# A change to a kernel

A Trainium2 kernel in raw Bass. Each change is traced through the code before it is run; then its result is given, and at the end why.

## The inputs

From the reference program:

~~~python
D_MODEL = 2048
BATCH = 1
SEQ = 256
DEPTH = 1
DEC_BATCH = 8
DEC_SEQ = 4
PAST_LEN = 1024
PAGE_SIZE = 128
HEAD_DIM = 128
A_GROUPS = ((128, 1), (512, 4), (2048, 16))
A_HPG = 2
A_HEADS = A_HPG * len(A_GROUPS)
A_QBLK = 128
B_HEADS = 4
B_BLOCK = 256
B_TOPK = 3
B_QBLK = 128
C_CHUNK = 128
C_GROUPS = 4
C_GROUP_DIM = 128
C_WIDTH = C_GROUPS * C_GROUP_DIM
D_WINDOWS = (2, 4, 8, 16)
D_GROUP_DIM = 128
D_WIDTH = len(D_WINDOWS) * D_GROUP_DIM
D_STATE = max(D_WINDOWS) - 1
D_FF = 5632
CONV_W = 3
REL_BUCKETS = 32
REL_MAX_EXACT = 16
REL_MAX_DIST = 2048
N_BIAS_HEADS = A_HEADS + B_HEADS
N_BRANCH = 4
EPS = 1e-6
NEG = -1e30
A_W = A_HEADS * HEAD_DIM
A_OUT = A_HPG * HEAD_DIM
B_W = B_HEADS * HEAD_DIM
OFF_AQ = 0
OFF_AK = OFF_AQ + A_W
OFF_AV = OFF_AK + A_W
OFF_BQ = OFF_AV + A_W
OFF_BK = OFF_BQ + B_W
OFF_BV = OFF_BK + B_W
OFF_C = OFF_BV + B_W
OFF_D = OFF_C + 2 * C_WIDTH
OFF_G = OFF_D + D_WIDTH
N_IN = OFF_G + N_BRANCH * D_MODEL
~~~

The reference program's inputs, by name, type and shape:

~~~text
x_prompt: float32 [1, 256, 2048]
x_sample: float32 [8, 4, 2048]
cache_win0: float32 [1, 8, 128, 2, 2, 128]
cache_win1: float32 [1, 8, 512, 2, 2, 128]
cache_win2: float32 [1, 8, 1024, 2, 2, 128]
cache_k: float32 [1, 80, 128, 4, 128]
cache_v: float32 [1, 80, 128, 4, 128]
page_table: int32 [8, 8]
state_pool: float32 [1, 8, 15, 512]
state_conv: float32 [1, 8, 2, 11264]
rel_bias_table: float32 [32, 10]
norm_mix_pre: float32 [1, 2048]
w_in: float32 [1, 2048, 13568]
c_ln_g: float32 [1, 512]
c_ws: float32 [1, 4, 128, 128]
c_bs: float32 [1, 4, 128]
d_w: float32 [1, 4, 128, 128]
d_scale: float32 [1, 512]
p_a: float32 [1, 256, 2048]
p_b: float32 [1, 512, 2048]
p_c: float32 [1, 512, 2048]
p_d: float32 [1, 512, 2048]
w_o: float32 [1, 2048, 2048]
norm_mix_post: float32 [1, 2048]
norm_ffn_pre: float32 [1, 2048]
w_up: float32 [1, 2048, 11264]
conv_w: float32 [1, 3, 11264]
conv_b: float32 [1, 11264]
w_down: float32 [1, 5632, 2048]
norm_ffn_post: float32 [1, 2048]
~~~

## The kernel

This version passes the check below. Parts that the changes do not touch are left out, as marked.

~~~python
from contextlib import ExitStack
import numpy as np
import concourse.bass as bass
from concourse import mybir
F32 = mybir.dt.float32
F32R = mybir.dt.float32r
I32 = mybir.dt.int32
ALU = mybir.AluOpType
ACT = mybir.ActivationFunctionType
AX = mybir.AxisListType
P = 128
D_MODEL, KC = 2048, 16
NP_TOK, NB, NT = 256, 8, 4
NS = NB * NT
TOK = NP_TOK + NS
DILATION = (1, 4, 16)
TAPS = 128
A_HEADS, B_HEADS, HPG = 6, 4, 2
N_HEADS = A_HEADS + B_HEADS
PAST, PAGE, NPG = 1024, 128, 8
WIN_LEN = (128, 512, 1024)
BLOCK_KEYS, N_BLOCKS = 256, 4
D_WIN = (2, 4, 8, 16)
HIST = 15
D_FF = 5632
FC = D_FF // P
SCALE = 128.0 ** -0.5
EPS = 1e-6
NEG = -1e30
Q_A, K_A, V_A, Q_B, K_B, V_B, U_C, V_C, X_D, N_MIX = 0, 6, 12, 18, 22, 26, 30, 34, 38, 42
OFF_G = N_MIX * P
O_CHUNK = (0, 2, 6, 10)
P_CHUNKS = (2, 4, 4, 4)
N_O = 14
SEG = 4
UNIT_COLS = 512
N_RAW, N_SPLIT = 4, 2
U_MIX = 44
U_GATE = U_MIX + 4 * 20
U_FFN = U_GATE + 16
XE = HIST + NP_TOK + NB * (HIST + NT)
XS = HIST + NP_TOK
HW = 2 + NP_TOK + NB * (2 + NT)
HS = 2 + NP_TOK
TAIL = 2 + NB * 2
class Count:
    def __init__(self, sem, known, key):
        self.sem, self.known, self.key = sem, known, key
        self.n, self.round = 0, None
    def step(self, name, by=1):
        self.n += by
        self.known[self.key, name] = (self.n, self.round)
        return by
    def begin(self, loop):
        self.start, self.round = self.n, loop
    def end(self, rounds):
        self.known[self.key, "per", self.round] = self.n - self.start
        self.n = self.start + rounds * (self.n - self.start)
        self.round = None
    def at(self, name, i=None, back=0):
        n, loop = self.known.get((self.key, name), (1, None))
        if loop is None:
            return n
        per = self.known.get((self.key, "per", loop), 0)
        n -= back * per
        assert n >= 0, (self.key, name)
        return n if i is None else i * per + n
def constants():
    def bucket(dist):
        n = np.maximum(dist, 0)
        big = 16 + (np.log(np.maximum(n, 1) / 16) / np.log(128.0) * 16).astype(np.int64)
        return np.where(n < 16, n, np.minimum(big, 31))
    def onehot(dist, ok):
        dist, ok = np.broadcast_arrays(np.asarray(dist), np.asarray(ok))
        rows = np.where(ok, bucket(dist), 32)
        return (rows[None] == np.arange(33).reshape((33,) + (1,) * rows.ndim)).astype(np.float32)
# ... lines 77 to 95 left out
    return {"c_prompt": prompt.reshape(33, 4 * 384), "c_sample": sample, "c_ramp": ramp,
            "c_spread": spread, "c_same": same, "c_rank": np.tile(np.arange(1, 5, dtype=np.float32), (16, 1))}
S_PAST, S_W0 = 0, PAST + 3
S_W1, S_W2 = S_W0 + 131, S_W0 + 259
S_CAUSAL = S_W2 + 64
S_SELF = S_CAUSAL + NT * NB * NS
S_ALL = S_SELF + NT * NB * NS
def build(nc, known, d, o, ctx):
    def sem(name):
        return ctx.enter_context(nc.semaphore(name))
    base = (nc.sbuf_base + 63) // 32 * 32
    CH = TOK * 4
    R_XN = base
    R_Z = R_XN + 2 * KC * CH
    R_RAW = R_Z + 49152
    R_SPLIT = R_RAW + N_RAW * 8192
    R_M = R_SPLIT + 2 * N_SPLIT * 8192
    R_VTOK = R_M + N_O * CH
    R_U = R_VTOK + 2 * 1280 * 4 + 256
    R_SMALL = R_M + 2 * KC * CH
    assert R_U + 10240 <= R_SMALL
    def sb(name, shape, dt, at):
        return nc.alloc_sbuf_tensor_at(name, shape, dt, offset=at)
    small = [R_SMALL]
    def keep(name, shape, dt=F32):
        n = 4
        for s in shape[1:]:
            n *= s
        at = small[0]
        small[0] += (n + 31) // 32 * 32
        return sb(name, shape, dt, at)
    xn_hi = sb("xn_hi", [P, KC, TOK], F32R, R_XN)
    xn_lo = sb("xn_lo", [P, KC, TOK], F32R, R_XN + KC * CH)
    Z = sb("Z", [P, N_MIX, TOK], F32, R_Z)
# ... lines 130 to 135 left out
    oh_prompt = sb("oh_prompt", [33, 4, 384], F32, R_Z + 3 * D_MODEL * 4 + KC * CH)
    x_T = sb("x_T", [P, KC, TOK], F32, R_M)
    prow = sb("prow", [88, 4, P], F32, R_M + KC * CH)
    nrow = sb("nrow", [72, P], F32, R_M + KC * CH + 2048)
    tabx = sb("tabx", [33, N_HEADS, P], F32, R_M + KC * CH + 2560)
    urow = sb("urow", [P, 4, 384], F32, R_U)
    U = sb("U", [P, N_HEADS, 256], F32, R_U)
# ... lines 143 to 148 left out
    dw = sb("dw", [P, 4, P], F32, R_RAW + 28928)
    Lp = sb("Lp", [P, 2, 768], F32, R_SPLIT)
    PTp = sb("PTp", [P, 2, 768], F32, R_SPLIT + 6144)
    k_tok = sb("k_tok", [P, 3, 1280], F32, R_SPLIT + 12288)
    ws_nat = sb("ws_nat", [P, 4, P], F32, R_SPLIT + 27648)
    ws_T = sb("ws_T", [P, 4, P], F32, R_SPLIT + 29696)
    v_tok = sb("v_tok", [P, 2, 1280], F32, R_VTOK)
    O = sb("O", [P, N_O, TOK], F32, R_M)
    oh_sample = sb("oh_sample", [33, S_ALL], F32, R_VTOK)
    QA = 176
    qpad_a = sb("qpad_a", [P, NB, QA], F32, R_VTOK + 13600)
    kv = [sb(f"kv{s}", [P, 4, 512], F32, R_Z + 8192 * s) for s in range(6)]
    bias_b = sb("bias_b", [16, PAST + NB * NS], F32, R_SPLIT)
    bias_a = sb("bias_a", [8, 320 + NB * 96], F32, R_SPLIT + 5120)
    kt_b = sb("kt_b", [P, 2, 512], F32, R_SPLIT + 9472)
    kt_a = sb("kt_a", [P, 4, 512], F32, R_SPLIT + 13568)
    L_b = sb("L_b", [16, PAST + NS], F32, R_SPLIT + 21760)
# ... lines 166 to 183 left out
    H = [sb(f"H{s}", [P, 4, HW], F32, R_M + 4896 * s) for s in range(2)]
# ... lines 185 to 195 left out
    stat = keep("stat", [P, 3, TOK])
    hist_rows = sb("hist_rows", [120, 512], F32, small[0])
    qpad_b = keep("qpad_b", [P, NB, 64])
    v_own = keep("v_own", [NS, 1280])
    z_own = keep("z_own", [P, 30, NS])
    tab = keep("tab", [33, N_HEADS])
    tab_t = keep("tab_t", [33, NT, N_HEADS, NT])
    tab_all = keep("tab_all", [33, N_HEADS, NT])
    pages = keep("pages", [1, NB * NPG], I32)
    ramp = keep("ramp", [P, 64])
    spread = keep("spread", [NT, NS])
    same = keep("same", [NS, NB])
    rank = keep("rank", [16, 4])
    bs = keep("bs", [1, 4, P])
# ... lines 210 to 219 left out
    NORM = {"mix_pre": 0, "mix_post": 16, "ffn_pre": 32, "ffn_post": 48, "c_ln": 64, "d_scale": 68}
    ps = nc.alloc_psum_tensor("ps", [P, 8, 512], F32)
    u_dram = nc.dram_tensor("u_dram", [N_HEADS, P, 384], F32)
    x_dram = nc.dram_tensor("x_dram", [P, KC, TOK], F32)
    def view(t, n_part, off, dims):
        a = t[:]
        return bass.AP(a.tensor, a.offset + off, [[a.ap[0][0], n_part]] + dims)
    pe = Count(sem("pe_done"), known, "pe")
    act = Count(sem("act_done"), known, "act")
    dve = Count(sem("dve_done"), known, "dve")
    pool = Count(sem("pool_done"), known, "pool")
    landed = {k: sem(f"landed_{k}") for k in
              ["prow", "nrow", "tab", "oh_prompt", "x", "u", "x_saved", "hist", "ws", "dw", "small", "pages",
               "oh_sample", "x_back", "crow"]}
    u_stored = [sem(f"u_stored{s}") for s in range(4)]
    w_landed = [sem(f"w_landed{s}") for s in range(N_RAW)]
    kv_landed = [sem(f"kv_landed{s}") for s in range(6)]
    win_landed = [[sem(f"win{w}_{x}_landed") for w in (1, 2, 0)] for x in ("keys", "values")]
    stored = sem("stored")
    copied = sem("copied")
    n_stored = [0]
# ... lines 241 to 243 left out
    q_put = sem("q_put")
# ... lines 245 to 253 left out
    def store(e, dst, src):
        n_stored[0] += 16
        e.dma_start(dst, src).then_inc(stored, 16)
    units = []
    for slot in range(HPG):
# ... lines 259 to 264 left out
    NU = len(units)
    def unit_no(u0, per, i, j):
        if isinstance(i, int):
            return u0 + per * i + j, (u0 + per * i + j) // N_RAW, j % N_RAW, j % N_SPLIT
        return i * per + (u0 + j), i * (per // N_RAW) + (u0 + j) // N_RAW, j % N_RAW, j % N_SPLIT
    def ffn_unit(i, j):
        if isinstance(i, int) and i == 0:
            return unit_no(U_FFN, 12, 0, j)
        return unit_no(U_FFN - 4, 12, i, j)
    def sample_steps(i, last):
        def name(x):
            return ("last", x) if last else x
        def at(count, x, back=0):
            if not last:
                return count.at(x, i, back=back)
            return count.at(x, NB - 2) if back else count.at(("last", x))
        return name, at
    @block.sync
    def _(sp):
        sp.dma_start(x_nat[:, 0:2, :], d["x_prompt"][0].rearrange("(m p) c -> p m c", p=P)).then_inc(landed["x"], 16)
        sp.dma_start(x_nat[0:NS, 2, :], d["x_sample"].rearrange("n t c -> (n t) c")).then_inc(landed["x"], 16)
        def load(no, src):
            u, _, slot, _ = no
            if not isinstance(u, int) or u >= N_RAW:
                need = u - (N_RAW - 1)
                if not isinstance(need, int):
                    need = sp.snap(sp.to_reg(need))
                    sp.wait_ge(landed["x"], 32)
                sp.wait_ge(lo_ready, need)
            sp.dma_start(w_raw[slot][:, 0:src.shape[1], 0:src.shape[2]], src).then_inc(w_landed[slot], 16)
        def rows(w, r0, k, c0, n=UNIT_COLS):
            return w[bass.ds(r0, k * P), bass.ds(c0, n)].rearrange("(k p) c -> p k c", p=P)
        w_in, w_up, w_down = d["w_in"][0], d["w_up"][0], d["w_down"][0]
        def mix_group(i, h, g):
            for j in range(4):
                load(unit_no(4, 8, i, 4 * h + j), rows(w_in, j * 512, SEG, g * UNIT_COLS))
        for j in range(4):
            load(unit_no(0, 8, 0, j), rows(w_in, j * 512, SEG, 0))
        for h in range(N_HEADS):
            sp.wait_ge(act.sem, act.at(("urow", h)))
            sp.dma_start(u_dram.ap()[h], urow[:, h % 4, :]).then_inc(u_stored[h % 4], 16)
        for s in range(4):
            sp.wait_ge(u_stored[s], 16 * len(range(s, N_HEADS, 4)))
        sp.dma_start(U[:, :, :], bass.AP(u_dram.ap().tensor, P - 1, [[383, P], [P * 384, N_HEADS], [1, 256]]))\
            .then_inc(landed["u"], 16)
        with sp.Fori(0, 4) as i:
            for h in range(2):
                mix_group(i, h, i * 2 + (1 + h))
        for j in range(4):
            load(unit_no(36, 8, 0, j), rows(w_in, j * 512, SEG, 9 * UNIT_COLS))
        for j in range(4):
            load(unit_no(40, 8, 0, j), rows(w_in, j * 512, SEG, 10 * UNIT_COLS, 256))
        def store(dst, src):
            n_stored[0] += 16
            sp.dma_start(dst, src).then_inc(stored, 16)
        for m in range(2):
            sp.wait_ge(act.sem, act.at(("k_tok", m)))
# ... lines 322 to 333 left out
        for g in range(3):
            L = WIN_LEN[g] + (NT if g == 2 else 0)
# ... lines 336 to 342 left out
        store(o[14][0].rearrange("n t c -> (n t) c"), vc_tok[0:NS, 2, :])
        sp.wait_ge(act.sem, act.at("xd_own"))
        store(o[7][0, 0], xd_rows[0:HIST, 0, :])
        for n in range(NB):
            store(o[15][0, n, HIST - NT:HIST], xd_rows[NT * n:NT * n + NT, 1, :])
        store(o[15][0, :, 0:HIST - NT], d["state_pool"][0, :, NT:HIST])
        sp.wait_ge(pe.sem, pe.at(("PV", NU - 1)))
        sp.wait_ge(dve.sem, dve.at(("P", NU - 1)))
        sp.wait_ge(pool.sem, pool.at("z_own"))
        sp.wait_ge(stored, n_stored[0])
        sp.dma_start(oh_sample[:, :], d["c_sample"]).then_inc(landed["oh_sample"], 16)
        sp.wait_ge(landed["pages"], 16)
        def page_loads(n, cache, half, slot):
            for q in range(4):
                page = sp.value_load(pages[0:1, bass.ds(n * NPG + (4 * half + q), 1)], min_val=0,
                                     max_val=cache.shape[0] - 1)
                sp.dma_start(kv[slot][:, q:q + 1, :], cache[bass.ds(page, 1)].rearrange("a p h e -> p a (h e)"))\
                    .then_inc(kv_landed[slot], 16)
        def window_loads(i, v):
            cols = slice(256 * v, 256 * v + 256)
            sp.dma_start(kv[2][:, :, cols], d["cache_win1"][0, bass.ds(i, 1), :, v]
                         .rearrange("a (p r) h e -> p (a r) (h e)", r=4)).then_inc(win_landed[v][0], 16)
            sp.dma_start(kv[3][0:64, :, cols], d["cache_win2"][0, bass.ds(i, 1), :, v]
                         .rearrange("a (p r) h e -> p (a r) (h e)", r=16)[:, 0:4, :]).then_inc(win_landed[v][1], 16)
            sp.dma_start(win0[:, cols], d["cache_win0"][0, bass.ds(i, 1), :, v].rearrange("a p h e -> p (a h e)"))\
                .then_inc(win_landed[v][2], 16)
        def next_keys(i, half):
            need = i * 8 + (4 * half + 4)
            if not isinstance(i, int):
                need = sp.snap(sp.to_reg(need))
                sp.wait_ge(landed["pages"], 16)
            sp.wait_ge(keys_turned, need)
            page_loads(i + 1, d["cache_k"][0], half, half)
        def sample_loads(i, first, last):
            def used(x):
                return pe.at(x, NB - 2) if last else pe.at(x, i, back=1)
            if not first:
                sp.wait_ge(pe.sem, used(("kTa", 3)))
            window_loads(i, 0)
            if not last:
                next_keys(i, 0)
            if not first:
                need = used("pv_b")
                if not last:
                    need = sp.snap(sp.to_reg(need))
                    sp.wait_ge(landed["pages"], 16)
                sp.wait_ge(pe.sem, need)
            for half in range(2):
                page_loads(i, d["cache_v"][0], half, 4 + half)
            if not first:
                sp.wait_ge(pe.sem, used("pv_a"))
            window_loads(i, 1)
            if not last:
                next_keys(i, 1)
        for half in range(2):
            page_loads(0, d["cache_k"][0], half, half)
        sample_loads(0, True, False)
        with sp.Fori(1, NB - 1) as i:
            sample_loads(i, False, False)
        sample_loads(NB - 1, False, True)
        with sp.Fori(0, 4) as i:
            for b in range(4):
                for j in range(4):
                    load(unit_no(U_MIX, 20, i, 5 * b + j),
                         rows(w_in, j * 512, SEG, i * UNIT_COLS + (OFF_G + b * D_MODEL)))
                load(unit_no(U_MIX, 20, i, 5 * b + 4), rows(d["p_" + "abcd"[b]][0], 0, P_CHUNKS[b], i * UNIT_COLS))
        with sp.Fori(0, 2) as i:
# ... lines 410 to 412 left out
        def up(i):
            for v in range(2):
                for j in range(4):
                    load(ffn_unit(i, 4 * v + j), rows(w_up, j * 512, SEG, i * UNIT_COLS + v * D_FF))
        def down(i):
            for j in range(4):
                load(ffn_unit(i, 8 + j if not (isinstance(i, int) and i == 11) else j),
                     rows(w_down, i * 512 - 512, SEG, j * UNIT_COLS))
# ... lines 421 to 435 left out
        for m in range(3):
# ... lines 437 to 440 left out
            else:
                store(o[1].rearrange("n t c -> (n t) c"), y_nat[0:NS, 2, :])
        sp.wait_ge(stored, n_stored[0])
        sp.wait_ge(copied, 16 * 16)
    @block.gpsimd
    def _(e):
        e.memset(ident[:, :], 0.0).then_inc(pool.sem, pool.step("ident0"))
        e.memset(ones[:, :], 1.0).then_inc(pool.sem, pool.step("ones"))
        e.wait_ge(pool.sem, pool.at("ident0"))
        e.affine_select(out=ident[:, :], in_=ident[:, :], compare_op=ALU.not_equal, fill=1.0, base=0,
                        pattern=[[-1, P]], channel_multiplier=1).then_inc(pool.sem, pool.step("ident"))
        e.wait_ge(pool.sem, pool.at("ident"))
        e.memset(tab[32:33, :], NEG).then_inc(pool.sem, pool.step("tab_neg"))
        e.wait_ge(pool.sem, pool.at("tab_neg"))
        e.memset(tab_t[:, :, :, :], 0.0).then_inc(pool.sem, pool.step("tab_t0"))
        e.wait_ge(lo_ready, U_MIX)
        e.wait_ge(z_copied, 11)
        e.memset(xe_a[:, :, 0:HIST], 0.0).then_inc(pool.sem, pool.step("xe0"))
        e.tensor_copy(xe_a[:, :, HIST:XS], Z[:, X_D:N_MIX, 0:NP_TOK]).then_inc(pool.sem, pool.step("xe1"))
        for c in range(4):
            e.tensor_copy(view(xe_a, P, c * XE + XS + HIST, [[HIST + NT, NB], [1, NT]]),
# ... lines 462 to 474 left out
        e.tensor_tensor(xe_a[:, 3, 15:XE], xe_b[:, 3, 15:XE], xe_b[:, 3, 7:XE - 8], ALU.add)\
            .then_inc(pool.sem, pool.step("s16"))
        e.wait_ge(act.sem, act.at("ws_T"))
        e.affine_select(out=ws_T[:, :, :], in_=ws_T[:, :, :], compare_op=ALU.is_ge, fill=0.0, base=0,
                        pattern=[[0, 4], [1, P]], channel_multiplier=-1).then_inc(pool.sem, pool.step("ws_T"))
        e.tensor_copy(z_own[:, :, :], Z[:, 0:30, NP_TOK:TOK]).then_inc(pool.sem, pool.step("z_own"))
        e.wait_ge(landed["oh_sample"], 16)
        e.memset(qpad_b[:, :, :], 0.0).then_inc(pool.sem, pool.step("qb0"))
        e.memset(qpad_a[:, :, :], 0.0).then_inc(pool.sem, pool.step("qa0"))
        e.memset(pt_a[:, :], 0.0).then_inc(pool.sem, pool.step("pt_a0"))
        e.wait_ge(pool.sem, pool.at("qa0"))
        for h in range(B_HEADS):
            e.tensor_copy(view(qpad_b, P, 20 * h, [[64, NB], [1, NT]]),
# ... lines 488 to 498 left out
        def sample_queries(i):
            if not isinstance(i, int):
                e.wait_ge(pe.sem, pe.at("own_b", i, back=1))
            e.tensor_copy(qs_b[:, :], view(qpad_b, P, i * 64, [[1, 64]])).then_inc(q_put, 1)
            if not isinstance(i, int):
                e.wait_ge(pe.sem, pe.at("s_a", i, back=1))
            e.tensor_copy(qs_a[:, :], view(qpad_a, P, i * QA, [[1, QA]])).then_inc(q_put, 1)
        sample_queries(0)
        with e.Fori(1, NB) as i:
# ... lines 508 to 527 left out
    def _(e):
        for name, dst, src in (
                ("nrow", nrow[0:16, :], d["norm_mix_pre"][0].rearrange("(c p) -> c p", p=P)),
                ("nrow", nrow[16:32, :], d["norm_mix_post"][0].rearrange("(c p) -> c p", p=P)),
                ("nrow", nrow[32:48, :], d["norm_ffn_pre"][0].rearrange("(c p) -> c p", p=P)),
                ("nrow", nrow[48:64, :], d["norm_ffn_post"][0].rearrange("(c p) -> c p", p=P)),
                ("nrow", nrow[64:68, :], d["c_ln_g"][0].rearrange("(c p) -> c p", p=P)),
                ("nrow", nrow[68:72, :], d["d_scale"][0].rearrange("(c p) -> c p", p=P)),
                ("tab", tab[0:32, :], d["rel_bias_table"]),
                ("prow", prow[:, 0:3, :], d["conv_w"][0].rearrange("w (c p) -> c w p", p=P)),
                ("prow", prow[:, 3, :], d["conv_b"][0].rearrange("(c p) -> c p", p=P)),
                ("oh_prompt", oh_prompt[:, :, :], d["c_prompt"].rearrange("b (g i) -> b g i", g=4)),
                ("pages", pages[:, :], d["page_table"].rearrange("n q -> (n q)").rearrange("(a m) -> a m", a=1)),
                ("small", bs[:, :, :], d["c_bs"]),
                ("small", ramp[:, :], d["c_ramp"].to_broadcast([P, 64])),
                ("small", spread[:, :], d["c_spread"]),
                ("small", same[:, :], d["c_same"]),
                ("small", rank[:, :], d["c_rank"])):
            e.dma_start(dst, src).then_inc(landed[name], 16)
        def hi(no, k=SEG, n=UNIT_COLS):
            u, r, slot, s = no
            e.wait_ge(w_landed[slot], r * 16 + 16)
            if not isinstance(u, int) or u >= N_SPLIT:
                e.wait_ge(unit_done, u - 1)
            e.activation(w_hi[s][:, 0:k, 0:n], w_raw[slot][:, 0:k, 0:n], ACT.Copy).then_inc(hi_ready, 1)
        def squares(tag, src, sq, q, ready):
            for s, v in ready:
                e.wait_ge(s, v)
            e.activation(sq[:, q], src[:, 4 * q:4 * q + 4, :], ACT.Square).then_inc(act.sem, act.step((tag, "sq", q)))
        def root(tag):
            e.wait_ge(dve.sem, dve.at((tag, "var")))
            e.activation(stat[:, 1, :], stat[:, 0, :], ACT.Sqrt).then_inc(act.sem, act.step((tag, "sd")))
        def norm_hi(tag, src, q):
            e.wait_ge(dve.sem, dve.at((tag, "w", 4 * q + 3)))
            e.activation(xn_hi[:, 4 * q:4 * q + 4, :], src[:, 4 * q:4 * q + 4, :], ACT.Copy)\
                .then_inc(act.sem, act.step((tag, "hi", q)))
        for c in range(1, KC, 2):
            e.wait_ge(pe.sem, pe.at(("xT", c)))
            e.activation(x_T[:, c, :], ps[:, 5, 0:TOK], ACT.Copy).then_inc(act.sem, act.step(("x_T", c)))
        e.wait_ge(dve.sem, dve.at(("x_T", KC - 2)))
        e.wait_ge(act.sem, act.at(("x_T", KC - 1)))
        e.dma_start(x_dram.ap(), x_T[:, :, :]).then_inc(landed["x_saved"], 16)
        for q in range(4):
            squares("mix_pre", x_T, sq_a, q, [])
        hi(unit_no(0, 8, 0, 0))
        root("mix_pre")
        hi(unit_no(0, 8, 0, 1))
        def bias_rows(h0, h1):
            for h in range(h0, h1):
                e.wait_ge(pe.sem, pe.at(("urow", h)))
                if h >= 4:
                    e.wait_ge(u_stored[h % 4], 16 * (h // 4))
                e.activation(urow[:, h % 4, :], ps[:, 4 + h % 3, 0:384], ACT.Copy)\
                    .then_inc(act.sem, act.step(("urow", h)))
        bias_rows(0, 2)
        norm_hi("mix_pre", xw, 0)
        bias_rows(2, 3)
        for q in range(1, 4):
            norm_hi("mix_pre", xw, q)
        bias_rows(3, 6)
        def z_out(g, side, n, done):
            e.wait_ge(unit_done, done)
            e.activation(Z[:, bass.ds(g * 4, n), :], ps[:, 4 * side:4 * side + n, 0:TOK], ACT.Copy).then_inc(z_copied, 1)
# ... lines 591 to 604 left out
                    z_out(8 + g, g, 4, 36 + 4 * g)
        z_out(10, 0, 2, U_MIX)
        e.wait_ge(unit_done, U_MIX)
        e.dma_start(ws_nat[:, :, :], d["c_ws"][0].rearrange("g t s -> t g s")).then_inc(landed["ws"], 16)
        e.wait_ge(lo_ready, U_MIX)
        e.dma_start(dw[:, :, :], d["d_w"][0].rearrange("g c e -> c g e")).then_inc(landed["dw"], 16)
        e.wait_ge(landed["u"], 16)
        e.dma_start(hist_rows[:, :], d["state_pool"][0].rearrange("n j c -> (n j) c")).then_inc(landed["hist"], 16)
        e.wait_ge(z_copied, 11)
        e.activation(Z[:, U_C:X_D, :], Z[:, U_C:X_D, :], ACT.Gelu_apprx_tanh).then_inc(act.sem, act.step("gelu"))
        for m in range(3):
            n = P if m < 2 else NS
            e.wait_ge(pe.sem, pe.at(("tok", 2 * m)))
# ... lines 618 to 628 left out
        e.activation(xd_rows[:, 1, :], ps[0:NS, 3, :], ACT.Copy).then_inc(act.sem, act.step("xd_own"))
        e.wait_ge(landed["x_saved"], 16)
        for c in range(4):
            e.wait_ge(pe.sem, pe.at(("dy", c)))
            e.activation(O[:, 10 + c, :], ps[:, (1, 2, 6, 7)[c], 0:TOK], ACT.Identity,
                         scale=gains[:, NORM["d_scale"] + c:NORM["d_scale"] + c + 1])\
                .then_inc(act.sem, act.step(("od", c)))
        def prompt_out(k):
            groups, oc, m = units[k]
            e.wait_ge(pe.sem, pe.at(("PV", k)))
            e.activation(O[:, oc, m * P:m * P + P], ps[:, 3 * (k % 2), 384:512], ACT.Copy)\
                .then_inc(act.sem, act.step(("O", k)))
# ... lines 641 to 651 left out
        def even_keys(n8, q):
            e.wait_ge(keys_turned, n8 + (q + 1))
            e.activation(kt_b[:, 0, :], ps[:, q % 3, :], ACT.Copy).then_inc(keys_even, 1)
# ... lines 655 to 735 left out
        def h_out(i, s, done):
            e.wait_ge(unit_done, done)
            e.wait_ge(conv_step, i * 24)
            e.wait_ge(tails_put, i * 6)
            e.wait_ge(pool.sem, pool.at(("H0", 1)))
            src = ps[:, 4 * s:4 * s + 4, :]
            e.activation(H[s][:, :, 2:HS], src[:, :, 0:NP_TOK], ACT.Copy).then_inc(h_copied, 1)
            e.activation(view(H[s], P, HS + 2, [[HW, 4], [NT + 2, NB], [1, NT]]),
                         view(ps, P, 2048 * s + NP_TOK, [[512, 4], [NT, NB], [1, NT]]), ACT.Copy).then_inc(h_copied, 1)
        def act_high(i):
            e.wait_ge(act_f, i)
            e.activation(act_hi[:, :, 0:NP_TOK], hc[0][:, :, 0:NP_TOK], ACT.Copy).then_inc(act_hi_ready, 1)
            e.activation(view(act_hi, P, NP_TOK, [[TOK, 4], [NT, NB], [1, NT]]),
                         view(hc[0], P, HS, [[HW, 4], [NT + 2, NB], [1, NT]]), ACT.Copy).then_inc(act_hi_ready, 1)
        def ffn_round(i):
            down = not isinstance(i, int) or i > 0
            u0 = ffn_unit(i, 0)[0]
            if not isinstance(i, int):
                hi(ffn_unit(i, 0))
                hi(ffn_unit(i, 1))
            if down:
                act_high(i)
            for j in range(2, 6):
                hi(ffn_unit(i, j))
            h_out(i, 0, u0 + 4)
            hi(ffn_unit(i, 6))
            hi(ffn_unit(i, 7))
            for j in (8, 9):
                hi(ffn_unit(i, j) if down else ffn_unit(1, j - 8))
# ... lines 765 to 796 left out
    def _(e):
        def lo(no, k=SEG, n=UNIT_COLS):
            u, _, slot, s = no
            e.wait_ge(hi_ready, u + 1)
            e.tensor_tensor(w_lo[s][:, 0:k, 0:n], w_raw[slot][:, 0:k, 0:n], w_hi[s][:, 0:k, 0:n].bitcast(F32),
                            ALU.subtract).then_inc(lo_ready, 1)
        def variance(tag, bank, n, name):
            e.wait_ge(pe.sem, pe.at(name))
            e.tensor_scalar(stat[:, 0, :], ps[:, bank, 0:TOK], 1.0 / n, EPS, ALU.mult, ALU.add)\
                .then_inc(dve.sem, dve.step((tag, "var")))
        def rstd(tag):
            e.wait_ge(act.sem, act.at((tag, "sd")))
            e.reciprocal(stat[:, 2, :], stat[:, 1, :]).then_inc(dve.sem, dve.step((tag, "rstd")))
            e.wait_ge(dve.sem, dve.at((tag, "rstd")))
        def scaled(tag, dst, src, q):
            g = NORM[tag]
            for c in range(4 * q, 4 * q + 4):
                e.scalar_tensor_tensor(out=dst[:, c, :], in0=src[:, c, :], scalar=gains[:, g + c:g + c + 1],
                                       in1=stat[:, 2, :], op0=ALU.mult, op1=ALU.mult)\
                    .then_inc(dve.sem, dve.step((tag, "w", c)))
        def norm_lo(tag, src, q):
            e.wait_ge(act.sem, act.at((tag, "hi", q)))
            e.tensor_tensor(xn_lo[:, 4 * q:4 * q + 4, :], src[:, 4 * q:4 * q + 4, :],
                            xn_hi[:, 4 * q:4 * q + 4, :].bitcast(F32), ALU.subtract)\
                .then_inc(dve.sem, dve.step((tag, "lo", q)))
        def norm(tag, dst, src, before):
            for q in (0, 1):
                scaled(tag, dst, src, q)
                before(q)
                norm_lo(tag, dst, q)
            for q in (2, 3):
                scaled(tag, dst, src, q)
            for q in (2, 3):
                norm_lo(tag, dst, q)
        for c in range(0, KC, 2):
            e.wait_ge(pe.sem, pe.at(("xT", c)))
            e.tensor_copy(x_T[:, c, :], ps[:, 4, 0:TOK]).then_inc(dve.sem, dve.step(("x_T", c)))
        e.wait_ge(landed["tab"], 16)
        e.wait_ge(pool.sem, pool.at("tab_t0"))
        e.tensor_copy(tabx[:, :, :], view(tab, 33, 0, [[1, N_HEADS], [0, P]])).then_inc(dve.sem, dve.step("tabx"))
        e.tensor_copy(view(tab_t, 33, 0, [[4, N_HEADS], [41, NT]]), view(tab, 33, 0, [[1, N_HEADS], [0, NT]]))\
            .then_inc(dve.sem, dve.step("tab_t"))
        e.tensor_copy(tab_all[:, :, :], view(tab, 33, 0, [[1, N_HEADS], [0, NT]]))\
            .then_inc(dve.sem, dve.step("tab_all"))
        e.wait_ge(pe.sem, pe.at("nrowT"))
        e.tensor_copy(gains[:, :], ps[:, 6, 0:72]).then_inc(dve.sem, dve.step("gains"))
        variance("mix_pre", 7, D_MODEL, ("mix_pre", "ss", 3))
        e.wait_ge(pe.sem, pe.at("prowT"))
        e.tensor_copy(conv[:, :, :], view(ps, P, 5 * 512, [[88, 4], [1, 88]])).then_inc(dve.sem, dve.step("conv"))
        rstd("mix_pre")
        e.wait_ge(act.sem, act.at(("x_T", KC - 1)))
        norm("mix_pre", xw, x_T, lambda q: lo(unit_no(0, 8, 0, q)))
        for j in range(2, 4):
            lo(unit_no(0, 8, 0, j))
        with e.Fori(0, 4) as i:
            for j in range(8):
                lo(unit_no(4, 8, i, j))
        for j in range(4):
            lo(unit_no(36, 8, 0, j))
        for j in range(4):
            lo(unit_no(40, 8, 0, j), n=256)
        e.wait_ge(pe.sem, pe.at("vsum"))
        e.wait_ge(lo_ready, U_MIX)
        e.scalar_tensor_tensor(out=vn[:, :, :], in0=view(ps, P, 6 * 512, [[0, 4], [1, TOK]]), scalar=-1.0 / 512,
                               in1=Z[:, V_C:X_D, :], op0=ALU.mult, op1=ALU.add).then_inc(dve.sem, dve.step("xc"))
        e.wait_ge(landed["x_saved"], 16)
        for m in range(3):
            e.wait_ge(pe.sem, pe.at(("tok", 2 * m + 1)))
# ... lines 865 to 928 left out
        def normalise(k):
            groups, oc, m = units[k]
            n = len(groups) * (m + 1) * P
            e.wait_ge(act.sem, act.at(("E", k)))
            e.reciprocal(col[:, 4 + k % 2:5 + k % 2], col[:, 2 + k % 2:3 + k % 2])\
                .then_inc(dve.sem, dve.step(("rs", k)))
            e.wait_ge(dve.sem, dve.at(("rs", k)))
            e.tensor_scalar(Lp[:, k % 2, 0:n], Lp[:, k % 2, 0:n], col[:, 4 + k % 2:5 + k % 2], None, ALU.mult)\
                .then_inc(dve.sem, dve.step(("P", k)))
# ... lines 938 to 955 left out
        def odd_keys(n8, q):
            e.wait_ge(keys_turned, n8 + (q + 1))
            e.tensor_copy(kt_b[:, 1, :], ps[:, q % 3, :]).then_inc(keys_odd, 1)
        def sample(i, last):
            name, at = sample_steps(i, last)
            def window_keys(b):
                n = 512 if b == 1 else 256
                e.wait_ge(pe.sem, at(pe, ("kTa", b)))
                e.tensor_copy(kt_a[:, b, 0:n], ps[:, (8 + b) % 3, 0:n]).then_inc(dve.sem, dve.step(name(("kt_a", b))))
            def then(ins, x):
                ins.then_inc(dve.sem, dve.step(name(x)))
                e.wait_ge(dve.sem, at(dve, x))
# ... lines 968 to 1097 left out
        def product(i):
            e.wait_ge(gelu_done, i)
            e.wait_ge(conv_step, i * 24)
            e.tensor_tensor(hc[0][:, :, 0:HW - 2], hc[0][:, :, 0:HW - 2], hc[1][:, :, 0:HW - 2], ALU.mult)\
                .then_inc(act_f, 1)
        def act_low(i):
            e.wait_ge(act_hi_ready, i * 2)
            e.tensor_tensor(act_lo[:, :, 0:NP_TOK], hc[0][:, :, 0:NP_TOK], act_hi[:, :, 0:NP_TOK].bitcast(F32),
                            ALU.subtract).then_inc(act_ready, 1)
            lo_own = view(act_lo, P, NP_TOK, [[TOK, 4], [NT, NB], [1, NT]])
            hi_own = act_hi[:, :, NP_TOK:TOK].rearrange("p c (n t) -> p c n t", t=NT).bitcast(F32)
            e.tensor_tensor(lo_own, view(hc[0], P, HS, [[HW, 4], [NT + 2, NB], [1, NT]]), hi_own,
                            ALU.subtract).then_inc(act_ready, 1)
        def y_add(i, j, no):
            e.wait_ge(unit_done, no[0] + 1)
            e.wait_ge(y_added, i * 4 + (j - 0))
            e.tensor_tensor(m_T[:, 4 * j:4 * j + 4, :], ps[:, 4 * (j % 2):4 * (j % 2) + 4, 0:TOK],
                            m_T[:, 4 * j:4 * j + 4, :], ALU.add).then_inc(y_added, 1)
        def ffn_round(i):
            fixed = isinstance(i, int)
            down, before = not fixed or i > 0, not fixed or i > 1
            if before:
                y_add(i - 1, 2, ffn_unit(i - 1, 10))
                lo(ffn_unit(i, 0))
                y_add(i - 1, 3, ffn_unit(i - 1, 11))
                lo(ffn_unit(i, 1))
            if down:
                product(i)
            lo(ffn_unit(i, 2))
            if down:
                act_low(i)
            for j in range(3, 7):
                lo(ffn_unit(i, j))
            conv_pair(i, 0, 0)
            lo(ffn_unit(i, 7))
# ... lines 1133 to 1177 left out
    def _(e):
        def turn(dst, src, n):
            return e.transpose(dst, src, ident[0:n, 0:n])
        def sums(tag, sq, q, bank):
            e.wait_ge(act.sem, act.at((tag, "sq", q)))
            for k in range(4):
                mm = e.matmul(ps[:, bank, 0:TOK], ones[:, :], sq[:, q, k, :], start=q == 0 and k == 0,
                              stop=q == 3 and k == 3)
            mm.then_inc(pe.sem, pe.step((tag, "ss", q)))
        def unit(no, x_hi, x_lo, k0, side, first, last, k=SEG, n=4):
            u, _, _, s = no
            e.wait_ge(lo_ready, u + 1)
            for r in range(k):
                for c in range(n):
                    dst = ps[:, 4 * side + c, 0:TOK]
                    cols = slice(c * P, c * P + P)
                    e.matmul(dst, w_hi[s][:, r, cols], x_hi[:, k0 + r, :], start=first and r == 0, stop=False)
                    e.matmul(dst, w_hi[s][:, r, cols], x_lo[:, k0 + r, :], start=False, stop=False)
                    mm = e.matmul(dst, w_lo[s][:, r, cols], x_hi[:, k0 + r, :], start=False,
                                  stop=last and r == k - 1)
            mm.then_inc(unit_done, 1)
# ... lines 1199 to 1208 left out
        def bias_rows(h0, h1):
            for h in range(h0, h1):
                if h >= 3:
                    e.wait_ge(act.sem, act.at(("urow", h - 3)))
                e.matmul(ps[:, 4 + h % 3, 0:384], tabx[:, h, :], oh_prompt[:, h // 2 if h < A_HEADS else 3, :],
                         start=True, stop=True).then_inc(pe.sem, pe.step(("urow", h)))
# ... lines 1215 to 1227 left out
        def group(nos, side, n=4):
            for j, no in enumerate(nos):
                unit(no, xn_hi, xn_lo, 4 * j, side, j == 0, j == 3, n=n)
# ... lines 1231 to 1234 left out
        e.wait_ge(act.sem, act.at(("urow", N_HEADS - 1)))
# ... lines 1236 to 1289 left out
        for m in range(3):
# ... lines 1291 to 1300 left out
            mm.then_inc(pe.sem, pe.step(("mix", m)))
        e.wait_ge(landed["dw"], 16)
        for c in range(4):
            e.wait_ge(dve.sem, dve.at(("pooled", c)))
            e.matmul(ps[:, (1, 2, 6, 7)[c], 0:TOK], dw[:, c, :], pooled[:, c, :], start=True, stop=True)\
                .then_inc(pe.sem, pe.step(("dy", c)))
        def logits(k):
            groups, oc, m = units[k]
            if k >= 2:
                e.wait_ge(act.sem, act.at(("O", k - 2)))
            for g, (qc, kc, _, _) in enumerate(groups):
                mm = e.matmul(ps[:, 3 * (k % 2) + g, 0:(m + 1) * P], Z[:, qc, m * P:m * P + P],
                              Z[:, kc, 0:(m + 1) * P], start=True, stop=True)
            mm.then_inc(pe.sem, pe.step(("S", k)))
# ... lines 1315 to 1321 left out
            e.wait_ge(dve.sem, dve.at(("P", k)))
# ... lines 1323 to 1327 left out
            e.wait_ge(act.sem, act.at(("pt", k)))
            for n, (g, b) in enumerate(blocks):
                v = groups[g][2]
                mm = e.matmul(ps[:, 3 * (k % 2), 384:512], v_tok[:, b, v * P:v * P + P],
                              PTp[:, k % 2, n * P:n * P + P], start=n == 0, stop=n == len(blocks) - 1)
            mm.then_inc(pe.sem, pe.step(("PV", k)))
        e.wait_ge(landed["oh_sample"], 16)
        e.wait_ge(act.sem, act.at(("O", NU - 1)))
        def head_rows(h0, nh, t=None):
            return view(tab_t, 33, t * 40 + h0 * 4, [[1, 4 * nh]]) if t is not None \
                else view(tab_all, 33, h0 * 4, [[1, 4 * nh]])
        def biased(dst, h0, nh, off, n, step):
            for t in range(NT):
                mm = e.matmul(dst, head_rows(h0, nh, t), oh_sample[:, off + step * t:off + step * t + n],
                              start=t == 0, stop=t == NT - 1)
            return mm
        for k in range(2):
            biased(ps[0:16, k, :], A_HEADS, 4, S_PAST + 3 + 512 * k, 512, -1).then_inc(pe.sem, pe.step(("bias_b", k)))
        biased(ps[0:8, 2, 0:128], 0, 2, S_W0 + 3, 128, -1)
        e.matmul(ps[0:8, 2, 128:256], head_rows(2, 2), oh_sample[:, S_W1:S_W1 + 128], start=True, stop=True)
        e.matmul(ps[0:8, 2, 256:320], head_rows(4, 2), oh_sample[:, S_W2:S_W2 + 64], start=True, stop=True)
        biased(ps[0:8, 3, 0:256], 0, 2, S_CAUSAL, 256, 256)
        biased(ps[0:8, 4, 0:256], 2, 2, S_SELF, 256, 256)
        biased(ps[0:8, 4, 256:512], 4, 2, S_SELF, 256, 256)
        biased(ps[0:16, 5, 0:256], A_HEADS, 4, S_CAUSAL, 256, 256).then_inc(pe.sem, pe.step("bias_a"))
        e.wait_ge(dve.sem, dve.at("bias"))
        def turn_keys(n, q, at):
            half, h = q // 4, q % 4
            if h == 0:
                e.wait_ge(kv_landed[half], n * 64 + 64)
            if q >= 3:
                e.wait_ge(keys_even if q % 2 else keys_odd, n * 4 + ((q - 3) // 2 + 1))
            elif at is not None:
                k = dve if q % 2 == 0 else act
                e.wait_ge(k.sem, at(k, ("kt_a", q + 1)))
            for pg in range(4):
                mm = turn(ps[:, q % 3, pg * P:pg * P + P], kv[half][:, pg, h * P:h * P + P], P)
            mm.then_inc(keys_turned, 1)
        def scores(n, q, at):
            half, h = q // 4, q % 4
            e.wait_ge(keys_odd if q % 2 else keys_even, n * 4 + (q // 2 + 1))
            if q == 0:
                e.wait_ge(q_put, n * 2 + 1)
                if at is not None:
                    e.wait_ge(dve.sem, at(dve, "L_b0"))
            e.matmul(ps[0:16, 4 + half, :], qs_b[:, 16 * h:16 * h + 16], kt_b[:, q % 2, :],
                     start=h == 0, stop=h == 3).then_inc(scored, 1)
        def keys(n, q0, q1, at):
            for q in range(q0, q1):
                turn_keys(n, q, at)
                if q:
                    scores(n, q - 1, at)
# ... lines 1380 to 1437 left out
            def value(x):
                return x if isinstance(x, int) else e.snap(e.to_reg(x))
# ... lines 1440 to 1527 left out
        def ffn_round(i):
            fixed = isinstance(i, int)
            for s in range(2):
                if not fixed or i > 0:
                    e.wait_ge(h_copied, i * 4 - 2 + 2 * s)
                    e.wait_ge(y_added, i * 4 - 1 + s)
                for j in range(4):
                    if fixed and i == 0 and s == 0:
                        e.wait_ge(dve.sem, dve.at(("ffn_pre", "lo", j)))
                    unit(ffn_unit(i, 4 * s + j), xn_hi, xn_lo, 4 * j, s, j == 0, j == 3)
            if not fixed or i > 0:
                down(i, 8)
        def down(i, j0):
            e.wait_ge(act_ready, i * 2)
            for j in range(4):
                if j < 2:
                    e.wait_ge(h_copied, i * 4 + (2 * j + 2) if j0 else 44)
                else:
                    e.wait_ge(y_added, i * 4 + (j - 1))
                unit(ffn_unit(i, j0 + j), act_hi, act_lo, 0, j % 2, True, True)
# ... lines 1548 to 1573 left out
_INS = ["x_prompt", "x_sample", "cache_win0", "cache_win1", "cache_win2", "cache_k", "cache_v", "page_table",
# ... lines 1575 to 1577 left out
_OUTS = [(1, 256, 2048), (8, 4, 2048), (1, 1, 128, 2, 2, 128), (1, 1, 256, 2, 2, 128), (1, 1, 256, 2, 2, 128),
# ... lines 1579 to 1581 left out
def kernel(**inputs):
# ... lines 1583 to 1587 left out
    for _ in range(2):
        nc = bacc.Bacc("TRN2", target_bir_lowering=False, num_devices=1, dynamic_dma_scratch_size=2048)
        d = {n: nc.dram_tensor(f"in_{n}", a.shape, mybir.dt.from_np(a.dtype), kind="ExternalInput").ap()
             for n, a in arrays.items()}
        o = [nc.dram_tensor(f"out_{i}", s, F32, kind="ExternalOutput").ap() for i, s in enumerate(_OUTS)]
# ... lines 1593 to 1597 left out
~~~

## The check

Each version is built for the chip and then run in the instruction-level simulator with its race detector on. The run must end, and the outputs must be finite and agree with the reference within bounds. A version can fail by a data race, a semaphore race, a deadlock, NaN or inf, wrong values, a read of memory that it has not written, or a refusal by the build. The simulator fills memory that was never written with NaN and refuses most reads of bytes that still belong to an earlier tile. The race detector takes semaphore waits and drains, with what follows from them, as order. Queue order serves between TensorE's matmuls and transposes, except in the row-tile case below; on another engine it does not order a compute instruction's write after an earlier compute instruction's read, whatever the distance. It also counts as data races, when nothing orders them, two engines on one PSUM bank and 32-partition quadrant, reads included; two matmuls from different row tiles of one tiling mode into one bank and quadrant; and two Pool instructions in which different Q7 cores both read or both write the same 16 partitions, the cores being counted from each operand's start partition. A wait on an engine's compute instruction covers its earlier compute instructions. Most reads of SBUF or PSUM bytes last written under another tensor's name are refused, padding included.

## Change 1, to the kernel above

~~~diff
--- before.py
+++ after.py
@@ -154,9 +154,10 @@
     ws_T = sb("ws_T", [P, 4, P], F32, R_SPLIT + 29696)
     v_tok = sb("v_tok", [P, 2, 1280], F32, R_VTOK)
     O = sb("O", [P, N_O, TOK], F32, R_M)
-    oh_sample = sb("oh_sample", [33, S_ALL], F32, R_VTOK)
+    oh_sample = sb("oh_sample", [65, S_ALL], F32, R_RAW)
+    oh_r = sb("oh_r", [65, S_ALL], F32R, R_RAW + S_ALL * 4)
     QA = 176
-    qpad_a = sb("qpad_a", [P, NB, QA], F32, R_VTOK + 13600)
+    qpad_a = sb("qpad_a", [P, NB, QA], F32, R_RAW)
     kv = [sb(f"kv{s}", [P, 4, 512], F32, R_Z + 8192 * s) for s in range(6)]
     bias_b = sb("bias_b", [16, PAST + NB * NS], F32, R_SPLIT)
     bias_a = sb("bias_a", [8, 320 + NB * 96], F32, R_SPLIT + 5120)
@@ -199,8 +200,11 @@
     v_own = keep("v_own", [NS, 1280])
     z_own = keep("z_own", [P, 30, NS])
     tab = keep("tab", [33, N_HEADS])
-    tab_t = keep("tab_t", [33, NT, N_HEADS, NT])
-    tab_all = keep("tab_all", [33, N_HEADS, NT])
+    tab2 = keep("tab2", [65, N_HEADS])
+    tab_t = keep("tab_t", [65, NT, N_HEADS, NT])
+    tab_all = keep("tab_all", [65, N_HEADS, NT])
+    tabr_t = keep("tabr_t", [65, NT, N_HEADS, NT], F32R)
+    tabr_all = keep("tabr_all", [65, N_HEADS, NT], F32R)
     pages = keep("pages", [1, NB * NPG], I32)
     ramp = keep("ramp", [P, 64])
     spread = keep("spread", [NT, NS])
@@ -229,7 +233,7 @@
     dve = Count(sem("dve_done"), known, "dve")
     pool = Count(sem("pool_done"), known, "pool")
     landed = {k: sem(f"landed_{k}") for k in
-              ["prow", "nrow", "tab", "oh_prompt", "x", "u", "x_saved", "hist", "ws", "dw", "small", "pages",
+              ["prow", "nrow", "tab", "tab2", "oh_prompt", "x", "u", "x_saved", "hist", "ws", "dw", "small", "pages",
                "oh_sample", "x_back", "crow"]}
     u_stored = [sem(f"u_stored{s}") for s in range(4)]
     w_landed = [sem(f"w_landed{s}") for s in range(N_RAW)]
@@ -300,16 +304,13 @@
                 load(unit_no(4, 8, i, 4 * h + j), rows(w_in, j * 512, SEG, g * UNIT_COLS))
         for j in range(4):
             load(unit_no(0, 8, 0, j), rows(w_in, j * 512, SEG, 0))
-        for h in range(N_HEADS):
-            sp.wait_ge(act.sem, act.at(("urow", h)))
-            sp.dma_start(u_dram.ap()[h], urow[:, h % 4, :]).then_inc(u_stored[h % 4], 16)
+        with sp.Fori(0, 4) as i:
+            for h in range(2):
+                mix_group(i, h, i * 2 + (1 + h))
         for s in range(4):
             sp.wait_ge(u_stored[s], 16 * len(range(s, N_HEADS, 4)))
         sp.dma_start(U[:, :, :], bass.AP(u_dram.ap().tensor, P - 1, [[383, P], [P * 384, N_HEADS], [1, 256]]))\
             .then_inc(landed["u"], 16)
-        with sp.Fori(0, 4) as i:
-            for h in range(2):
-                mix_group(i, h, i * 2 + (1 + h))
         for j in range(4):
             load(unit_no(36, 8, 0, j), rows(w_in, j * 512, SEG, 9 * UNIT_COLS))
         for j in range(4):
@@ -346,11 +347,13 @@
         for n in range(NB):
             store(o[15][0, n, HIST - NT:HIST], xd_rows[NT * n:NT * n + NT, 1, :])
         store(o[15][0, :, 0:HIST - NT], d["state_pool"][0, :, NT:HIST])
+        sp.wait_ge(stored, n_stored[0])
+        sp.wait_ge(pe.sem, pe.at(("dy", 3)))
+        for row, dst, n in ((0, 0, 32), (0, 32, 32), (32, 64, 1)):
+            sp.dma_start(oh_sample[dst:dst + n, :], d["c_sample"][row:row + n, :]).then_inc(landed["oh_sample"], 16)
         sp.wait_ge(pe.sem, pe.at(("PV", NU - 1)))
         sp.wait_ge(dve.sem, dve.at(("P", NU - 1)))
         sp.wait_ge(pool.sem, pool.at("z_own"))
-        sp.wait_ge(stored, n_stored[0])
-        sp.dma_start(oh_sample[:, :], d["c_sample"]).then_inc(landed["oh_sample"], 16)
         sp.wait_ge(landed["pages"], 16)
         def page_loads(n, cache, half, slot):
             for q in range(4):
@@ -452,6 +455,8 @@
         e.wait_ge(pool.sem, pool.at("ident"))
         e.memset(tab[32:33, :], NEG).then_inc(pool.sem, pool.step("tab_neg"))
         e.wait_ge(pool.sem, pool.at("tab_neg"))
+        e.memset(tab2[64:65, :], NEG).then_inc(pool.sem, pool.step("tab2_neg"))
+        e.wait_ge(pool.sem, pool.at("tab2_neg"))
         e.memset(tab_t[:, :, :, :], 0.0).then_inc(pool.sem, pool.step("tab_t0"))
         e.wait_ge(lo_ready, U_MIX)
         e.wait_ge(z_copied, 11)
@@ -478,7 +483,9 @@
         e.affine_select(out=ws_T[:, :, :], in_=ws_T[:, :, :], compare_op=ALU.is_ge, fill=0.0, base=0,
                         pattern=[[0, 4], [1, P]], channel_multiplier=-1).then_inc(pool.sem, pool.step("ws_T"))
         e.tensor_copy(z_own[:, :, :], Z[:, 0:30, NP_TOK:TOK]).then_inc(pool.sem, pool.step("z_own"))
-        e.wait_ge(landed["oh_sample"], 16)
+        e.wait_ge(landed["oh_sample"], 48)
+        e.tensor_copy(oh_r[:, :], oh_sample[:, :]).then_inc(pool.sem, pool.step("oh_r"))
+        e.wait_ge(pool.sem, pool.at("oh_r"))
         e.memset(qpad_b[:, :, :], 0.0).then_inc(pool.sem, pool.step("qb0"))
         e.memset(qpad_a[:, :, :], 0.0).then_inc(pool.sem, pool.step("qa0"))
         e.memset(pt_a[:, :], 0.0).then_inc(pool.sem, pool.step("pt_a0"))
@@ -534,6 +541,8 @@
                 ("nrow", nrow[64:68, :], d["c_ln_g"][0].rearrange("(c p) -> c p", p=P)),
                 ("nrow", nrow[68:72, :], d["d_scale"][0].rearrange("(c p) -> c p", p=P)),
                 ("tab", tab[0:32, :], d["rel_bias_table"]),
+                ("tab2", tab2[0:32, :], d["rel_bias_table"]),
+                ("tab2", tab2[32:64, :], d["rel_bias_table"]),
                 ("prow", prow[:, 0:3, :], d["conv_w"][0].rearrange("w (c p) -> c w p", p=P)),
                 ("prow", prow[:, 3, :], d["conv_b"][0].rearrange("(c p) -> c p", p=P)),
                 ("oh_prompt", oh_prompt[:, :, :], d["c_prompt"].rearrange("b (g i) -> b g i", g=4)),
@@ -579,6 +588,9 @@
                     e.wait_ge(u_stored[h % 4], 16 * (h // 4))
                 e.activation(urow[:, h % 4, :], ps[:, 4 + h % 3, 0:384], ACT.Copy)\
                     .then_inc(act.sem, act.step(("urow", h)))
+            for h in range(h0, h1):
+                e.wait_ge(act.sem, act.at(("urow", h)))
+                e.dma_start(u_dram.ap()[h], urow[:, h % 4, :]).then_inc(u_stored[h % 4], 16)
         bias_rows(0, 2)
         norm_hi("mix_pre", xw, 0)
         bias_rows(2, 3)
@@ -608,7 +620,6 @@
         e.dma_start(ws_nat[:, :, :], d["c_ws"][0].rearrange("g t s -> t g s")).then_inc(landed["ws"], 16)
         e.wait_ge(lo_ready, U_MIX)
         e.dma_start(dw[:, :, :], d["d_w"][0].rearrange("g c e -> c g e")).then_inc(landed["dw"], 16)
-        e.wait_ge(landed["u"], 16)
         e.dma_start(hist_rows[:, :], d["state_pool"][0].rearrange("n j c -> (n j) c")).then_inc(landed["hist"], 16)
         e.wait_ge(z_copied, 11)
         e.activation(Z[:, U_C:X_D, :], Z[:, U_C:X_D, :], ACT.Gelu_apprx_tanh).then_inc(act.sem, act.step("gelu"))
@@ -753,9 +764,11 @@
             if not isinstance(i, int):
                 hi(ffn_unit(i, 0))
                 hi(ffn_unit(i, 1))
+            if isinstance(i, int):
+                hi(ffn_unit(i, 2))
             if down:
                 act_high(i)
-            for j in range(2, 6):
+            for j in range(3 if isinstance(i, int) else 2, 6):
                 hi(ffn_unit(i, j))
             h_out(i, 0, u0 + 4)
             hi(ffn_unit(i, 6))
@@ -832,12 +845,8 @@
             e.wait_ge(pe.sem, pe.at(("xT", c)))
             e.tensor_copy(x_T[:, c, :], ps[:, 4, 0:TOK]).then_inc(dve.sem, dve.step(("x_T", c)))
         e.wait_ge(landed["tab"], 16)
-        e.wait_ge(pool.sem, pool.at("tab_t0"))
+        e.wait_ge(pool.sem, pool.at("tab_neg"))
         e.tensor_copy(tabx[:, :, :], view(tab, 33, 0, [[1, N_HEADS], [0, P]])).then_inc(dve.sem, dve.step("tabx"))
-        e.tensor_copy(view(tab_t, 33, 0, [[4, N_HEADS], [41, NT]]), view(tab, 33, 0, [[1, N_HEADS], [0, NT]]))\
-            .then_inc(dve.sem, dve.step("tab_t"))
-        e.tensor_copy(tab_all[:, :, :], view(tab, 33, 0, [[1, N_HEADS], [0, NT]]))\
-            .then_inc(dve.sem, dve.step("tab_all"))
         e.wait_ge(pe.sem, pe.at("nrowT"))
         e.tensor_copy(gains[:, :], ps[:, 6, 0:72]).then_inc(dve.sem, dve.step("gains"))
         variance("mix_pre", 7, D_MODEL, ("mix_pre", "ss", 3))
@@ -848,6 +857,20 @@
         norm("mix_pre", xw, x_T, lambda q: lo(unit_no(0, 8, 0, q)))
         for j in range(2, 4):
             lo(unit_no(0, 8, 0, j))
+        e.wait_ge(landed["tab2"], 32)
+        e.wait_ge(pool.sem, pool.at("tab_t0"))
+        e.tensor_copy(view(tab_t, 65, 0, [[4, N_HEADS], [41, NT]]), view(tab2, 65, 0, [[1, N_HEADS], [0, NT]]))\
+            .then_inc(dve.sem, dve.step("tab_t"))
+        e.tensor_copy(tab_all[:, :, :], view(tab2, 65, 0, [[1, N_HEADS], [0, NT]]))\
+            .then_inc(dve.sem, dve.step("tab_all"))
+        e.wait_ge(dve.sem, dve.at("tab_all"))
+        e.tensor_copy(tabr_t[:, :, :, :], tab_t[:, :, :, :]).then_inc(dve.sem, dve.step("tabr_t0"))
+        e.tensor_copy(tabr_all[:, :, :], tab_all[:, :, :]).then_inc(dve.sem, dve.step("tabr_all0"))
+        e.wait_ge(dve.sem, dve.at("tabr_all0"))
+        e.tensor_tensor(tabr_t[32:64, :, :, :], tab_t[32:64, :, :, :], tabr_t[32:64, :, :, :].bitcast(F32),
+                        ALU.subtract).then_inc(dve.sem, dve.step("tabr_t"))
+        e.tensor_tensor(tabr_all[32:64, :, :], tab_all[32:64, :, :], tabr_all[32:64, :, :].bitcast(F32),
+                        ALU.subtract).then_inc(dve.sem, dve.step("tabr"))
         with e.Fori(0, 4) as i:
             for j in range(8):
                 lo(unit_no(4, 8, i, j))
@@ -1121,9 +1144,12 @@
                 lo(ffn_unit(i, 0))
                 y_add(i - 1, 3, ffn_unit(i - 1, 11))
                 lo(ffn_unit(i, 1))
+            if fixed:
+                lo(ffn_unit(i, 2))
             if down:
                 product(i)
-            lo(ffn_unit(i, 2))
+            if not fixed:
+                lo(ffn_unit(i, 2))
             if down:
                 act_low(i)
             for j in range(3, 7):
@@ -1331,21 +1357,22 @@
                 mm = e.matmul(ps[:, 3 * (k % 2), 384:512], v_tok[:, b, v * P:v * P + P],
                               PTp[:, k % 2, n * P:n * P + P], start=n == 0, stop=n == len(blocks) - 1)
             mm.then_inc(pe.sem, pe.step(("PV", k)))
-        e.wait_ge(landed["oh_sample"], 16)
+        e.wait_ge(pool.sem, pool.at("oh_r"))
+        e.wait_ge(dve.sem, dve.at("tabr"))
         e.wait_ge(act.sem, act.at(("O", NU - 1)))
         def head_rows(h0, nh, t=None):
-            return view(tab_t, 33, t * 40 + h0 * 4, [[1, 4 * nh]]) if t is not None \
-                else view(tab_all, 33, h0 * 4, [[1, 4 * nh]])
+            return view(tabr_t, 65, t * 40 + h0 * 4, [[1, 4 * nh]]) if t is not None \
+                else view(tabr_all, 65, h0 * 4, [[1, 4 * nh]])
         def biased(dst, h0, nh, off, n, step):
             for t in range(NT):
-                mm = e.matmul(dst, head_rows(h0, nh, t), oh_sample[:, off + step * t:off + step * t + n],
+                mm = e.matmul(dst, head_rows(h0, nh, t), oh_r[:, off + step * t:off + step * t + n],
                               start=t == 0, stop=t == NT - 1)
             return mm
         for k in range(2):
             biased(ps[0:16, k, :], A_HEADS, 4, S_PAST + 3 + 512 * k, 512, -1).then_inc(pe.sem, pe.step(("bias_b", k)))
         biased(ps[0:8, 2, 0:128], 0, 2, S_W0 + 3, 128, -1)
-        e.matmul(ps[0:8, 2, 128:256], head_rows(2, 2), oh_sample[:, S_W1:S_W1 + 128], start=True, stop=True)
-        e.matmul(ps[0:8, 2, 256:320], head_rows(4, 2), oh_sample[:, S_W2:S_W2 + 64], start=True, stop=True)
+        e.matmul(ps[0:8, 2, 128:256], head_rows(2, 2), oh_r[:, S_W1:S_W1 + 128], start=True, stop=True)
+        e.matmul(ps[0:8, 2, 256:320], head_rows(4, 2), oh_r[:, S_W2:S_W2 + 64], start=True, stop=True)
         biased(ps[0:8, 3, 0:256], 0, 2, S_CAUSAL, 256, 256)
         biased(ps[0:8, 4, 0:256], 2, 2, S_SELF, 256, 256)
         biased(ps[0:8, 4, 256:512], 4, 2, S_SELF, 256, 256)
~~~

### Trace

1. The hunks, in the diff's order.
- oh_sample grows to 65 rows and moves from R_VTOK to R_RAW. oh_r (F32R) is new at R_RAW + 4·S_ALL. qpad_a moves from R_VTOK + 13600 to R_RAW.
- tab2, tabr_t and tabr_all are added; tab_t and tab_all go to 65 rows. Semaphore landed["tab2"] is added.
- SP: the u_dram stores leave, and the U load moves behind the mix loads.
- SP: the oh_sample load becomes three DMAs after `stored` and ("dy", 3), ahead of the PV wait.
- Pool: tab2 memset; wait 48; copy into oh_r.
- ACT: two tab2 loads; the urow stores now issue here; the landed["u"] wait goes; hi(2) is earlier for fixed rounds.
- DVE: table copies move and split into high and low; lo(2) is earlier for fixed rounds.
- PE: bias matmuls read tabr_* and oh_r over 65 rows.

2. Sizes. S_W0 = 1027, S_W1 = 1158, S_W2 = 1286, S_CAUSAL = 1350, S_SELF = 1350 + 1024 = 2374, S_ALL = 3398. So oh_sample is R_RAW+0..13592 and oh_r is 13592..27184. dw starts at 28928, so it is untouched. qpad_a is 8·176·4 = 5632 bytes, R_RAW+0..5632. The small area grows by about 0.9 KB, a small growth.

3. urow stores on ACT. Could a call wait on a store it has yet to issue? bias_rows(0,2) stores 0 and 1, (2,3) stores 2, (3,6) stores 3, 4, 5. Inside (3,6), h=4 waits u_stored[0] >= 16 (store 0, issued) and h=5 waits u_stored[1] >= 16 (store 1, issued). If the left-out call is (6,10), h=6..9 need stores 2..5, all issued. Each store has `e.wait_ge(act.sem, act.at(("urow", h)))` in front. No cycle in the printed calls.

4. The U load. SP waits for all four u_stored totals (48, 48, 32, 32) before it overwrites urow's bytes with U, so the read is finished. The mix loads ahead of it need only landed["x"] and lo_ready. The removed ACT wait on landed["u"] stood before the hist_rows load; hist_rows lies in the small area, not on U. The readers of U are in left-out lines, so whether they wait themselves is not visible.

5. Tables. tab2[0:32] and [32:64] come by DMA (32 counts), and row 64 by Pool memset; tab_t0 comes after tab2_neg on Pool, which waits its own semaphore. DVE waits for both before reading 65 rows. tab_t off the diagonal is zero by memset. tabr_t rows 32..63 become value minus rounded value after `e.wait_ge(dve.sem, dve.at("tabr_all0"))`; both operands start at partition 32. The one-hot rows 0..31 are loaded twice and row 32 goes to 64, so high + low + NEG sums correctly. PE waits `tabr` and `oh_r`. tabx needs only tab and tab_neg, and it has both.

6. oh_sample at R_RAW. What lived there? w_raw units up to 43, then the xe, vn and pooled kind of buffers in left-out lines. The printed wait ("dy", 3) covers mix and dy on PE, with the DVE pooled steps behind it; `stored` covers row buffers. Any further reader is unseen. Pool waits 48 = 3·16, copies to oh_r, waits for it, and only then memsets qpad_a over oh_sample. That reuse is ordered.

7. FFN. For a fixed round, hi(2) waits unit_done for unit 1 and lo(2) waits hi_ready; PE units 0 and 1 come before unit 2 and do not need act_high or product. ACT and DVE swap in the same way, so the printed part shows no cycle; conv_pair is partly left out.

8. qpad_a's lifetime, end side. Who reads it last? Pool, `e.tensor_copy(qs_a[:, :], view(qpad_a, P, i * QA, [[1, QA]]))`, for i = 0..7. First trip: no PE wait. Middle, i=4: after s_a of sample 3. Last, i=7: after s_a of sample 6; it reads partition bytes 4928..5632 of R_RAW and raises q_put to 16.

9. Who writes R_RAW next? w_raw[0] is R_RAW..8192. After `sample_loads(NB - 1, False, True)`, SP goes straight into `with sp.Fori(0, 4)` with unit_no(U_MIX, 20, i, 0): at i=0 u=44, slot 0. Its waits are landed["x"] >= 32, long met, and lo_ready >= 44-3 = 41. lo_ready has been 44 since the mix phase (`e.wait_ge(lo_ready, U_MIX)` on Pool stands before all sampling). So nothing in load() holds it back.

10. What does SP know at that point? sample_loads(7) waits for ("kTa", 3), "pv_b" and "pv_a", all at NB-2, that is sample 6. None is a wait on q_put. Does pv_a(6) on PE imply Pool's qs_a copy for 7? PE reads qs_a(7) only in sample 7; the earliest next-sample wait printed is `e.wait_ge(q_put, n * 2 + 1)`, 15 for n=7, which covers qs_b(7) only. The sixteenth count, from the qs_a copy, comes after it on Pool, and Pool may issue that copy only once s_a(6) is done. For pv_a(6) to follow it, sample 6 would have to wait for sample 7's window query, which nothing printed does.

11. Correction check: could the keys_turned or kv waits close it? next_keys is skipped for the last sample; the latest call was for i=6 with need 56 and 48+4 = 52. That is turned keys, again PE progress that needs no qs_a(7). The `landed["pages"]` wait is old. The Pool loop body after sample_queries and the `sample`/`merge` parts are partly left out, but a chain from that copy to pv_a(6) would be needed there, and the queue itself has no such purpose.

12. So the DMA into w_raw[0] (bytes 0..8192) and Pool's last read of qpad_a (bytes 4928..5632) are unordered. In simulated time Pool probably reads first, since it starts at s_a(6) and the DMA at pv_a(6), so values would stay right; between this DMA and Pool's copy the detector counts order by semaphore waits and drains, with what follows from them, not by simulated time. Before the change qpad_a sat outside w_raw. oh_r under w_raw[1..3] is safe: bias_a on PE precedes every sample.

13. F32R legality: oh_r and tabr_* are written as F32R by Pool and DVE, and both matmul operands are F32R, with N at most 512 and K=65. The Trainium skill states no rule against odd element offsets beyond element alignment.

14. Weighing: the table, row and store changes close on printed lines. The one open access is the write of gate unit 44 over qpad_a while sample 7's slice may be unread; nothing printed orders it on any schedule. The forecast is a data race in SBUF, with unseen chains as the residual doubt.

Verdict before the run: it fails with a data race (chance of passing: 14 in 100).

### Result

The version was refused by the build.

~~~text
AssertionError: SBUF tensor oh_r_85 offset=101816 not aligned to 32
  line 1621, in kernel: build(nc, known, d, o, ctx)
  line 158, in build: oh_r = sb("oh_r", [65, S_ALL], F32R, R_RAW + S_ALL * 4)
  line 118, in sb: return nc.alloc_sbuf_tensor_at(name, shape, dt, offset=at)
~~~

## Trying a fix

The refusal concerns only oh_r: its offset 101816 is not a multiple of 32, and it is placed by `R_RAW + S_ALL * 4`, new in the change. S_ALL is 3398, so the term is 13592 = 424·32 + 24, and 101816 also leaves 24; R_RAW itself is aligned. Step 2 computed that start without testing it. Rounding the term up to 13600 is enough: oh_r then ends at R_RAW + 27192, below dw at 28928. The other printed placements of the change are aligned. The build stopped before the race of steps 8 to 12 could show, so that is mended too: SP waits for all 2·NB = 16 counts of q_put before gate unit 44 overwrites qpad_a, which orders Pool's last slice read first.

~~~diff
--- before.py
+++ after.py
@@ -156,5 +156,5 @@
     O = sb("O", [P, N_O, TOK], F32, R_M)
     oh_sample = sb("oh_sample", [65, S_ALL], F32, R_RAW)
-    oh_r = sb("oh_r", [65, S_ALL], F32R, R_RAW + S_ALL * 4)
+    oh_r = sb("oh_r", [65, S_ALL], F32R, R_RAW + (S_ALL * 4 + 31) // 32 * 32)
     QA = 176
     qpad_a = sb("qpad_a", [P, NB, QA], F32, R_RAW)
@@ -404,4 +404,5 @@
             sample_loads(i, False, False)
         sample_loads(NB - 1, False, True)
+        sp.wait_ge(q_put, 2 * NB)
         with sp.Fori(0, 4) as i:
             for b in range(4):
~~~

The rounded offset clears the assertion, and eight more bytes fit below dw. The new wait adds no printed cycle: Pool's sixteenth count needs s_a of sample 6, and every load for sampling is issued before SP waits. What remains is unseen: Pool's memset of pt_a no longer waits for the prompt's PV, readers of U or R_RAW stand in left-out lines, and the small area grows by 864 bytes. A pass is somewhat likelier than not. Chance of passing: 62 in 100.

The patched version passed the check.

The run confirms the cause: with the start rounded up, the build accepts `oh_r` and the check passes, though the patched version was not run on a chip. The patch cures the refusal for eight bytes of padding. The q_put wait was never run apart, so "the race" stays unproven; its need partly rests on left-out lines. That wait gives up SP's freedom to issue the gate loads before Pool's last `qs_a` copy is done. Placing `qpad_a` clear of `w_raw` would be another place to mend.

## Why change 1 failed

An SBUF tensor placed with `alloc_sbuf_tensor_at` needs an offset that is a multiple of 32; the build's own assertion states it. Before the change the lines were protected because no printed placement was derived from the unrounded size of `oh_sample`. The only tensor placed just behind it, `qpad_a`, used a literal offset that was already rounded up.

On a chip. The build refuses this version, so no program exists and nothing reaches a chip.

The trace in hindsight. Step 2 went wrong: it compared the new range only with `dw` and never divided the start by 32. Step 13, as to addresses, looked at element alignment alone and let the operand through. Step 7 has a slip that changes nothing: `e.wait_ge(unit_done, u - 1)` for unit 2 of a round is met once that round's unit 0 is done, not unit 1, since w_hi has two slots.

The printed code hints at the rule. `base` is rounded with `// 32 * 32`, and `keep` rounds each size with `(n + 31) // 32 * 32`. Every other printed offset is a multiple of 32, so the new one stands out.

Steps 8 to 12 named a second fault, the load of unit 44 against the last read of `qpad_a`. Their numbers hold, but no run shows that race. The patched version cannot have it, because SP waits for the count of the last `qs_a` copy. Step 14 called that load the one open access and forecast a data race, which was the wrong outcome: the build refuses this version before any access can run.

To carry over. When a change places an SBUF tensor at a hand-computed offset with `alloc_sbuf_tensor_at`, take every new offset modulo 32 before tracing any order, above all where the offset is another tensor's unrounded size.
